# A change to a kernel

A Trainium2 kernel in raw Bass. Each change is traced through the code before it is run; then its result is given, and at the end why.

## The inputs

From the reference program:

~~~python
D_MODEL = 1024
BATCH = 1
SEQ = 512
DEPTH = 1
FOX_HEADS = 4
FOX_HEAD_DIM = D_MODEL // 16
RET_HEADS = 4
RET_HEAD_DIM = D_MODEL // 16
GDN_HEADS = 4
GDN_HEAD_DIM = D_MODEL // 8
FOX_WIDTH = FOX_HEADS * FOX_HEAD_DIM
RET_WIDTH = RET_HEADS * RET_HEAD_DIM
GDN_WIDTH = GDN_HEADS * GDN_HEAD_DIM
D_MIX = FOX_WIDTH + RET_WIDTH + GDN_WIDTH
Q_BLOCK = 128
RET_CHUNK = 128
GDN_CHUNK = 64
CONV_WIDTH = 4
RET_ANGLE_BASE = 10000.0
N_GROUPS = 4
EXPERTS_PER_GROUP = 8
TOP_K_EXPERTS = 2
EXPERT_FF = D_MODEL // 4
NORM_EPS = 1e-6
IN_SPLITS = (FOX_WIDTH, FOX_WIDTH, FOX_WIDTH, FOX_HEADS,
             RET_WIDTH, RET_WIDTH, RET_WIDTH, RET_WIDTH,
             GDN_WIDTH, GDN_WIDTH, GDN_WIDTH, GDN_WIDTH, GDN_HEADS, GDN_HEADS)
D_IN = sum(IN_SPLITS)
kernel_name = "hybrid_fox_retnet_gdn_hmoe"
F32 = jnp.float32
~~~

The reference program's inputs, by name, type and shape:

~~~text
x: float32 [1, 512, 1024]
norm1_w: float32 [1, 1024]
w_in: float32 [1, 1024, 3852]
fox_forget_bias: float32 [1, 4]
gdn_conv_w: float32 [1, 4, 1536]
gdn_a_log: float32 [1, 4]
gdn_dt_bias: float32 [1, 4]
gdn_norm_w: float32 [1, 128]
w_out: float32 [1, 1024, 1024]
norm2_w: float32 [1, 1024]
router_group_w: float32 [1, 1024, 4]
router_group_b: float32 [1, 4]
router_expert_w: float32 [1, 1024, 32]
router_expert_b: float32 [1, 4, 8]
expert_w1: float32 [1, 4, 8, 1024, 256]
expert_w3: float32 [1, 4, 8, 1024, 256]
expert_w2: float32 [1, 4, 8, 256, 1024]
final_norm_w: float32 [1024]
~~~

## The kernel

This version passes the check below. Parts that the changes do not touch are left out, as marked.

~~~python
from contextlib import ExitStack
import math
import numpy as np
import concourse.bass as bass
from concourse import mybir
F32 = mybir.dt.float32
F32R = mybir.dt.float32r
BF16 = mybir.dt.bfloat16
I32 = mybir.dt.int32
U32 = mybir.dt.uint32
ACT = mybir.ActivationFunctionType
ALU = mybir.AluOpType
AX_X = mybir.AxisListType.X
P = 128
# ... lines 15 to 19 left out
NH = 4
# ... lines 21 to 30 left out
LEVELS = 6
HB = P // 2
# ... lines 33 to 41 left out
GIDX = {g[1]: i for i, g in enumerate(GROUPS)}
# ... lines 43 to 53 left out
for _g, (_n, _i, _parts, _, _, _, _kind) in enumerate(GRANULES):
# ... lines 55 to 68 left out
for _i in range(LEVELS):
    AFTER[18 + _i].append(("lv", 0, _i))
# ... lines 71 to 73 left out
for _i in range(LEVELS - 1):
    AFTER[25 + _i].append(("lv", 1, _i))
AFTER[26].append(("silu",))
AFTER[29] += [("lv", 1, LEVELS - 1), ("fin", 1)]
FOX = [(u // T, u % T) for u in range(NH // 2 * T)]
# ... lines 79 to 82 left out
RS = {0: (0, 0), 1: (0, 2), 3: (2, 0), 4: (2, 2)}
RO = {2: (0, 1), 5: (2,), 6: (3,)}
MT = [4, 5, 6, 7, 2, 3]
PW = [S - j * P for j in range(T)]
POFF = [sum(PW[:j]) for j in range(T)]
def tensor_orders():
    a, b = [("par",)], [("xT", t, i) for t in range(T) for i in range(2)]
    for g in range(GR_IN):
        if g % 2 == 0:
            kind = GROUPS[g // 2][0]
            a += [("y", g // 2, n) for n in range(T if kind == "n" else 2)]
        for task in AFTER[g]:
            if task[0] == "vt":
                b.append(task)
            elif task[0] == "gcum":
                b.append(task)
            elif task[0] in ("ss", "ssT"):
                b.append(task)
            elif task[0] == "kt":
                b.append(task)
            elif task[0] == "prep":
                b += [(n, task[1]) for n in ("bB", "KK", "QK")]
            elif task[0] == "xt":
# ... lines 106 to 114 stand in the diff
                    b += [("wT", t), ("u0", t)]
    b += [("rT", i) for i in range(4)]
    for k in range(KSTEPS):
        if k < NFOX:
            a += [("fS", k, i) for i in range(2)]
        if 1 <= k <= NFOX:
            a += [("fT", k - 1, i) for i in range(2)]
        if k >= 2:
            a.append(("fO", k - 2))
        if k in WS:
            b.append(("wS", WS[k]))
        if k in OO:
            b.append(("o", OO[k]))
            if OO[k] < T - 1:
                b.append(("Sp", OO[k]))
        if k in RS:
            n, j0 = RS[k]
            b += [("rS", n + i, j) for j in (j0, j0 + 1) for i in range(2)]
        for n in RO.get(k, ()):
            b.append(("rO", n))
    b += [("mT", c) for c in MT]
    for n in range(NOUT):
        a += [("y", NIN + n, t) for t in range(T)]
# ... lines 138 to 154 left out
for _name, _n in [("ident", P), ("eps", 1), ("eps128", 1), ("ones", P), ("iota", CAP), ("tok1", T), ("thr", 8),
                  ("desc", NE), ("gdesc", NG), ("rankm", P), ("tri", P), ("strict", P), ("negmask", P), ("nM1", HB), ("id64", HB),
                  ("cos", T * 32), ("sin", T * 32), ("nM", (LEVELS - 1) * HB), ("dm", NH * S)]:
# ... lines 158 to 161 left out
def constant_table():
# ... lines 163 to 167 left out
    row, col = r[:, None], r[None, :]
    put("tri", row <= col)
    put("rankm", row < col)
    put("ident", row == col)
# ... lines 172 to 175 left out
    blk = row // HB * HB + np.arange(HB)[None, :]
    put("nM1", -((row % 2 == 0) & (blk == row + 1)).astype(np.float32))
    put("id64", row == blk)
    lv = []
    for n in range(LEVELS - 1):
        b = 2 << n
        lv.append(-((row // (2 * b) == blk // (2 * b)) & (row % (2 * b) >= b) & (blk % (2 * b) < b)).astype(np.float32))
    put("nM", np.stack(lv, 1))
# ... lines 184 to 202 left out
def build(nc, consts, x, n1w, w_in, foxb, convw, alog, dtb, gnw, w_out, n2w, rgw, rgb, rew, reb,
# ... lines 204 to 216 left out
    with ExitStack() as ctx:
        def at(name, shape, offset, dt=F32):
            return nc.alloc_sbuf_tensor_at(name, shape, dt, offset=BASE + offset)
        def sem(name):
            return ctx.enter_context(nc.semaphore(name))
        arena = ctx.enter_context(nc.sbuf_tensor("arena", [P, (229344 - BASE) // 4 - 16], F32))
        CT = at("CT", [P, NCONST], C0)
        def const(name, *dims):
            a, n = CONST[name]
            v = CT[:, a:a + n]
            return v if not dims else v.rearrange(dims[0], **dims[1])
        tri, ident, strict = const("tri"), const("ident"), const("strict")
        maskb = const("negmask").bitcast(BF16)
        ones, eps = const("ones"), const("eps")
        nM = const("nM", "p (l n) -> p l n", dict(l=LEVELS - 1))
        id64 = const("id64")
        dm = const("dm", "p (h n) -> p h n", dict(h=NH))
        cosT = const("cos", "p (t n) -> p t n", dict(t=T))
        sinT = const("sin", "p (t n) -> p t n", dict(t=T))
# ... lines 236 to 281 left out
        Nm, Xm, Um, Ym, Dm = (pair(n, i) for i, n in enumerate(("Nm", "Xm", "Um", "Ym", "Dm")))
        two = lambda a: a.rearrange("p (a b) n -> p a b n", a=2)
        gb01 = at("gb01", [P, 2, 2, 2, P], R9 + 12 * KB)
        gB = [gb01[:, 0], gb01[:, 1]] + [mix[:, 2 * i:2 * i + 2, 0:256].rearrange("p a (b n) -> p a b n", b=2) for i in range(2)]
        def compact(a, n):
            return a.rearrange("p h n -> p (h n)")[:, n * NH * HB:(n + 1) * NH * HB].rearrange("p (h n) -> p h n", h=NH)
        Xc, Uc, Yc = [compact(a, 0) for a in Xm], [compact(a, 1) for a in Xm], [compact(a, 0) for a in Ym]
        UP, DN = slice(0, HB), slice(HB, P)
# ... lines 290 to 311 left out
        az, e8, dd, sv, qv, hv = (sml(80 + 32 * i, 32).rearrange("p (t n) -> p t n", t=T) for i in range(6))
        eb, beta, gg, ea = sml(272, 16), sml(288, 16), sml(304, 16), sml(320, 4)
        cum = sml(336, 48)
        _, egc, tl, etl, bgc, sp8 = sml(384, 16), sml(400, 16), sml(416, 16), sml(432, 16), sml(448, 16), sml(464, 32)
        sp8 = sp8.rearrange("p (t n) -> p t n", t=T)
        lf, lfc = sml(496, 16), sml(608, 16)
        rowsG, rowsF = small[0:16, 640:768], small[0:16, 768:896]
        ssk, ssq, rks, br, bgr, etr = (sml(512 + 16 * i, 16) for i in range(6))
        pb = [ctx.enter_context(nc.psum_tensor(f"bank{i}", [P, 512], F32)) for i in range(8)]
        full = [sem(f"full{i}") for i in range(8)]
        free = [sem(f"free{i}") for i in range(8)]
        s_const = sem("s_const"); s_const2 = sem("s_const2"); s_n1 = sem("s_n1"); s_cw = sem("s_cw"); s_par = sem("s_par")
        s_x = [sem(f"s_x{t}") for t in range(T)]
        raw_full = [sem(f"raw_full{i}") for i in range(3)]
        whi_done = sem("whi_done"); wlo_done = sem("wlo_done"); half_used = sem("half_used")
        ssx_done = sem("ssx_done"); xn_done = sem("xn_done"); hhi_done = sem("hhi_done")
        act_self = sem("act_self"); dve_self = sem("dve_self"); pool_self = sem("pool_self")
        tap0_done = sem("tap0_done"); silu_done = sem("silu_done")
        z_in = sem("z_in"); gexp_in = sem("gexp_in"); gexp_done = sem("gexp_done"); gates_done = sem("gates_done")
        cum_done = sem("cum_done"); rows_done = sem("rows_done"); cexp_done = sem("cexp_done")
        vb_done = sem("vb_done"); s_bw = sem("s_bw"); s_cB = sem("s_cB"); s_gB = [sem(f"s_gB{t}") for t in range(T)]; xe_done = sem("xe_done")
        sq_done = sem("sq_done"); root_done = sem("root_done"); ss_read = sem("ss_read"); kt_done = sem("kt_done")
        d_raw = sem("d_raw"); d_exp = sem("d_exp"); ds_ready = sem("ds_ready")
# ... lines 335 to 341 stand in the diff
        s_out = sem("s_out")
        def psum(name):
            return pb[BANK[name][0]]
        def part(a, g):
            n, w = len(GRANULES[g][3]), GRANULES[g][5]
            if n == HK:
                return a[:, :, 0:w]
            return a.rearrange("p c n -> p (c n)")[:, 0:n * w].rearrange("p (c n) -> p c n", c=n)
        def out_chunks(n):
            c0, w = OUTB[n]
            return range(c0 // P, (c0 + w) // P)
        def vb4(name, r=slice(0, P)):
            return psum(name)[r, 0:NH * HB].rearrange("p (h n) -> p h n", h=NH)
        def wait_full(e, name):
            b, n = BANK[name]
            e.wait_ge(full[b], n + 1)
        def wait_read(e, name):
            b, n = BANK[name]
            e.wait_ge(free[b], n + 1)
        def release(ins, name):
            return ins.then_inc(free[BANK[name][0]], 1)
        tcol = {"v0": 8, "v1": 10, "k0": 4, "k1": 6, "q0": 0, "q1": 2}
        CONVN = {"v0": 0, "v1": 2, "k0": 4, "k1": 6, "q0": 8, "q1": 10}
# ... lines 365 to 423 left out
        s_rw = sem("s_rw"); ss2_done = sem("ss2_done"); s_h2d = sem("s_h2d")
        rf_done = sem("rf_done"); one_set = sem("one_set"); pass_done = sem("pass_done"); rw_ready = sem("rw_ready"); lg_used = sem("lg_used"); ssp_done = sem("ssp_done"); ssp_sum = sem("ssp_sum"); r2_done = sem("r2_done")
        rexp_in = sem("rexp_in"); rexp_done = sem("rexp_done")
        m_done = sem("m_done"); route_done = sem("route_done")
        slots_freed = sem("slots_freed")
        w1_full = [sem(f"w1_full{i}") for i in range(4)]
        w3_full = [sem(f"w3_full{i}") for i in range(3)]
        w2_full = [sem(f"w2_full{i}") for i in range(3)]
        sel_ready = sem("sel_ready"); idx_full = sem("idx_full"); idx_ready = sem("idx_ready"); gathered = [sem(f"gathered{i}") for i in range(3)]
        xt_full = sem("xt_full"); xt_ready = sem("xt_ready"); up_full = sem("up_full"); gate_full = sem("gate_full"); sa_ready = sem("sa_ready"); loop_self = sem("loop_self"); next_rank = sem("next_rank"); pool_step = sem("pool_step")
        hid_ready = sem("hid_ready"); ht_full = sem("ht_full"); ht_ready = sem("ht_ready")
        oyA = sem("oyA"); oyB = sem("oyB"); scattered = [sem(f"scattered{i}") for i in range(3)]; s_fn = sem("s_fn")
        s_y = [sem(f"s_y{t}") for t in range(T)]
        s_zero = sem("s_zero"); zero_set = sem("zero_set"); gw_ready = sem("gw_ready"); tok_ready = sem("tok_ready"); rows_half = sem("rows_half"); w1_half = sem("w1_half")
        selt_full = sem("selt_full"); last_full = sem("last_full"); yy_done = sem("yy_done")
        LAST = [(0, 1), (2, 3), (4, 7), (5, 6)]
        acc_done = sem("acc_done")
        ssf_done = sem("ssf_done"); fin_done = sem("fin_done")
# ... lines 442 to 460 left out
        def _(sp):
# ... lines 462 to 465 left out
            sp.dma_start(n1b[:, :], n1w[0:1, :].broadcast_to([P, D])).then_inc(s_n1, 16)
# ... lines 467 to 481 left out
            for dst, src in ((PDT[:, :], dtb[0:1, :].broadcast_to([P, 4])),
                             (PAL[:, :], alog[0:1, :].broadcast_to([P, 4])),
                             (PFB[:, :], foxb[0:1, :].broadcast_to([P, 4])),
                             (PRB[:, 0:NG], rgb[0:1, :].broadcast_to([P, NG])),
                             (PRB[:, NG:], reb.rearrange("a g e -> a (g e)").broadcast_to([P, NE])),
                             (PGN[:, :], gnw[0:1, :].broadcast_to([P, P]))):
# ... lines 488 to 492 left out
            def keys_in():
                for h in range(NH):
                    sp.dma_start(cB8[:, h, :].rearrange("p (t n) -> p t n", t=T),
                                 cbd.ap()[0:1].rearrange("o (t h) p -> o h t p", h=NH)[:, h].broadcast_to([P, T, P])
                                 ).then_inc(s_cB, 16)
            def rows_in(t):
                sp.dma_start(gB[t], cbd.ap()[1:2, NH * t:NH * (t + 1), :].rearrange("o (a b) n -> o a b n", a=2).broadcast_to([P, 2, 2, P])
# ... lines 500 to 583 left out
            sp.dma_start(fnb[:, :], fnw.rearrange("(a d) -> a d", a=1).broadcast_to([P, D])).then_inc(s_fn, 16)
# ... lines 585 to 593 left out
        def _(pe):
            order = {0: list(ORDER_A), 1: list(ORDER_B)}
            def begin(name):
                b, n = BANK[name]
                assert order[b // 4].pop(0) == name, name
                if n:
                    pe.wait_ge(free[b], n)
                return pb[b]
            def end(ins, name):
                ins.then_inc(full[BANK[name][0]], 1)
            def granule(g, ready=None, between=None):
# ... lines 605 to 607 left out
                for b in range(T if kind == "n" else 2):
# ... lines 609 to 611 left out
                    ps = begin(name) if at == 0 else psum(name)
# ... lines 613 to 615 left out
                    for c, kc in enumerate(chunks):
# ... lines 617 to 623 left out
                            o = ps[:, :]
                            terms = ((hi[:, c, ch], hHi[:, kc, :]), (hi[:, c, ch], hLo[:, kc, :]),
                                     (lo[:, c, ch], hHi[:, kc, :]))
                        for i, (l, r) in enumerate(terms):
                            m = pe.matmul(o, l, r, start=(at == 0 and c == 0 and i == 0),
                                          stop=(at == parts - 1 and kc == chunks[-1] and i == 2), skip_group_check=True)
                    if at == parts - 1:
                        end(m, name)
                    if at < parts - 1 and b == (T if kind == "n" else 2) - 1:
                        m.then_inc(half_used, 1)
                    if between is not None:
                        between(b)
            def four(name, f):
                ps = begin(name)
                for h in range(NH):
                    o = ps[:, h * P:(h + 1) * P]
                    m = f(h, o)
                end(m, name)
            def blocks(name, f, parts=(UP, DN)):
                ps = begin(name)
                for h in range(NH):
                    for r in parts:
                        m = f(h, r, ps[r, h * HB:(h + 1) * HB])
# ... lines 647 to 652 stand in the diff
                    pe.wait_ge(silu_done, h + 1)
                    four(k, lambda t, o: pe.transpose(o, vS[h % 2][:, t * P:(t + 1) * P], ident))
                elif k[0] == "gcum":
                    pe.wait_ge(gates_done, 1)
                    ps = begin(k)
                    mm(ps[:, 0:16], tri, gg)
                    mm(ps[:, 16:32], ones, gg)
                    pe.matmul(ps[:, 32:48], tri, lf, start=True, stop=False)
                    pe.matmul(ps[:, 32:48], ones, lfc, start=False, stop=True)
                    mm(ps[0:16, 64:192], gg, tri)
                    pe.matmul(ps[0:16, 192:320], lf, tri, start=True, stop=False)
                    end(pe.matmul(ps[0:16, 192:320], lfc, ones, start=False, stop=True), k)
                elif k[0] == "ss":
                    ps = begin(k)
                    for h in range(NH):
                        pe.wait_ge(sq_done, NH * k[1] + h + 1)
                        m = mm(ps[32 * h:32 * h + 32, :], ones[:, 0:32], nrm[NH * k[1] + h][:, :])
                    end(m, k)
                elif k[0] == "ssT":
                    wait_read(pe, ("ss", k[1]))
                    four(k, lambda t, o: pe.transpose(o, sst[:, t * P:(t + 1) * P], ident))
                elif k[0] == "kt":
                    h = k[1]
                    four(k, lambda t, o: pe.transpose(o, kT[:, h, t * P:(t + 1) * P], ident))
                elif k[0] == "prep":
# ... lines 678 to 711 stand in the diff
                        wait_read(pe, ("Up", t, LEVELS - 1))
                        pe.wait_ge(kt_done, NH)
                        four(("wT", t), lambda h, o: mm(o, kbg[:, t, h, :], Um[i][:, h, :]))
                        four(("u0", t), lambda h, o: mm(o, Um[i][:, h, :], vb[:, t, h, :]))
            pe.wait_ge(s_const, 16)
            pe.wait_ge(s_cw, 16)
            name = ("par",)
            end(pe.transpose(begin(name)[:, 0:48], PW48[:, :], ident[0:48, 0:48]), name)
            def turn_tokens(t):
                pe.wait_ge(xn_done, t + 1)
                for i in range(2):
                    four(("xT", t, i), lambda c, o: pe.transpose(o, X0[:, t, (4 * i + c) * P:(4 * i + c + 1) * P], ident))
            turn_tokens(0)
            turn_tokens(1)
            for g in range(GR_IN):
                granule(g, between=lambda b: turn_tokens(b + 2) if g == 0 and b + 2 < T else None)
                for k in AFTER[g]:
                    task(k)
            for i in range(4):
                src = rq if i < 2 else rk
                pe.wait_ge(rot_done, 1 if i < 2 else 2)
                four(("rT", i), lambda t, o: pe.transpose(o, src[:, t, (i % 2) * P:(i % 2 + 1) * P], ident))
            pe.wait_ge(y_copied, 6)
            for k in range(KSTEPS):
                if k < NFOX:
                    pr, t = FOX[k]
                    w = (t + 1) * P
                    two = [begin(("fS", k, i)) for i in range(2)]
                    for i in range(2):
                        hp = slice(i * HD, (i + 1) * HD)
                        pe.matmul(two[i][:, 0:w], fqT[hp, pr, t * P:(t + 1) * P], fkT[hp, pr, 0:w], start=True, stop=False)
                    for i in range(2):
                        end(pe.matmul(two[i][:, t * P:w], maskb[:, P:2 * P], maskb[:, 0:P], start=False, stop=True), ("fS", k, i))
                if k in WS:
                    n = WS[k]
                    wait_read(pe, ("Sp", n - 1))
                    four(("wS", n), lambda h, o: mm(o, kbg[:, n, h, :], St[:, h, :]))
                if k in OO:
                    n = OO[k]
                    name = ("o", n)
                    ps = begin(name)
# ... lines 753 to 760 left out
                    end(m, name)
                    if n < T - 1:
                        four(("Sp", n), lambda h, o: mm(o, ktail[:, n, h, :], vb[:, n, h, :]))
                if k in RS:
# ... lines 765 to 767 left out
                    for j in (j0, j0 + 1):
                        pair_banks = [begin(("rS", n + i, j)) for i in range(2)]
                        for i in range(2):
                            hp = slice(i * HD, (i + 1) * HD)
                            end(mm(pair_banks[i][:, 0:PW[j]], rkT[hp, n // 2, j * P:(j + 1) * P], rqT[hp, n // 2, j * P:S]),
                                ("rS", n + i, j))
                for n in RO.get(k, ()):
                    name = ("rO", n)
                    ps = begin(name)
# ... lines 777 to 783 left out
                    end(m, name)
                if 1 <= k <= NFOX:
                    pr, t = FOX[k - 1]
                    for i in range(2):
                        name = ("fT", k - 1, i)
                        pe.wait_ge(pf_ready, 2 * k - 1 + i)
                        ps = begin(name)
                        for j in range(t + 1):
                            m = pe.transpose(ps[:, j * P:(j + 1) * P], Pf[(k - 1) % 2][i][:, j * P:(j + 1) * P], ident)
                        end(m, name)
                if k >= 2:
                    pr, t = FOX[k - 2]
# ... lines 796 to 798 left out
                    ps = begin(name)
                    for j in range(t + 1):
                        for i in range(2):
                            h = 2 * pr + i
                            m = pe.matmul(ps[i * HD:(i + 1) * HD, 0:P], fv[:, j, h * HD:(h + 1) * HD], PT[(k - 2) % 2][i][:, j, :],
                                          start=(j == 0), stop=(j == t), skip_group_check=True)
                    end(m, name)
            def attention_tile(b):
                wait_read(pe, ("fO", T + b))
            def turn_mixed(q):
                for c in QUARTERS[q]:
                    if c == 2:
                        pe.wait_ge(mixr_done, 1)
                    elif c >= 4:
                        pe.wait_ge(mixg_done, c - 3)
                    four(("mT", c), lambda t, o: pe.transpose(o, mix[:, t, c * P:(c + 1) * P], ident))
            for q, chunks in enumerate(QUARTERS):
# ... lines 816 to 821 left out
            def turn_x2(n, i):
# ... lines 823 to 825 left out
                four(("hT", c), lambda t, o: pe.transpose(o, x2[:, t, c * P:(c + 1) * P], ident))
            def logits(n, i):
                c = out_chunks(n)[i]
                ps = begin(("lg",)) if c == 0 else psum(("lg",))
# ... lines 830 to 836 left out
            def turn_last(t):
                wait_read(pe, ("y", NIN + NOUT - 1, t))
                for i, c in enumerate((KC - 2, KC - 1)):
                    name = ("hT", c) if t < T - 1 else ("hTl",)
                    ps = begin(name) if t == 0 or (t == T - 1 and i == 0) else psum(name)
                    at = t * P if t < T - 1 else i * P
                    m = pe.transpose(ps[:, at:at + P], x2[:, t, c * P:(c + 1) * P], ident)
                    if t == T - 2 or (t == T - 1 and i == 1):
                        end(m, name)
            def last_logits():
                for name, tiles, chunks in ((("hT", KC - 2), range(T - 1), (KC - 2,)), (("hT", KC - 1), range(T - 1), (KC - 1,)),
                                            (("hTl",), (T - 1,), (KC - 2, KC - 1))):
                    wait_read(pe, name)
                    for c in chunks:
                        for t in tiles:
                            m = pe.matmul(psum(("lg",))[:, t * (NG + NE):(t + 1) * (NG + NE)], x2T[:, c, t * P:(t + 1) * P],
                                          rw[:, c, :], start=False, stop=(c == KC - 1), skip_group_check=True)
                end(m, ("lg",))
            for n in range(1, NOUT):
                some = len(out_chunks(n - 1))
                granule(GR_IN + 2 * n + 2, between=lambda b: turn_x2(n - 1, b) if b < some else None)
                def pieces(b):
                    if b < some:
# ... lines 860 to 865 left out
            idb = ident.bitcast(BF16)
# ... lines 867 to 872 left out
            ps = begin(name)
            for t in range(T):
# ... lines 875 to 877 left out
                if t < T - 1:
                    pe.matmul(ps[:, (t + 1) * NE:T * NE], onesb[:, :],
                              Mb[:, t * NE:(t + 1) * NE].unsqueeze(1).broadcast_to([P, T - 1 - t, NE]),
# ... lines 881 to 884 left out
            end(m, name)
# ... lines 886 to 901 left out
            def turn(U, s, use):
                pe.wait_ge(gathered[s], use * 16 + 16)
                pe.wait_ge(xt_ready, 2 * U + 2)
                for c in range(KC):
                    m = pe.transpose(pb[1 + c // 4][:, (c % 4) * P:(c % 4 + 1) * P], xg[s][:, c * P:(c + 1) * P], ident)
# ... lines 907 to 924 left out
            def unit(p, u):
# ... lines 926 to 939 left out
                if u == PAIRS - 1:
                    pe.wait_ge(idx_ready, U + 2)
                    for t in range(T):
                        m = pe.transpose(pb[0][:, t * P:(t + 1) * P], sel[:, t, :, :].rearrange("p a n -> p (a n)"), ident)
# ... lines 944 to 956 left out
                for c in range(2):
                    m = pe.transpose(pb[4][:, c * P:(c + 1) * P], hid[:, c, :], ident)
# ... lines 959 to 974 left out
            for t in range(T):
                for i, b in enumerate(LAST[t]):
# ... lines 977 to 990 left out
        def _(act):
            cnt = [0]
            def link(ins):
                cnt[0] += 1
                ins.then_inc(act_self, 1)
                act.wait_ge(act_self, cnt[0])
# ... lines 997 to 1005 left out
            def high_part(t):
                for i in range(2):
                    name = ("xT", t, i)
                    wait_full(act, name)
                    act.activation(hHi[:, 4 * i:4 * i + 4, t * P:(t + 1) * P],
                                   psum(name)[:, :].rearrange("p (c n) -> p c n", n=P), ACT.Copy).then_inc(hhi_done, 1)
# ... lines 1012 to 1023 left out
            def evac(n):
                kind, what, _, w = GROUPS[n]
                if kind == "n":
                    for t in range(T):
                        name = ("y", n, t)
                        wait_full(act, name)
                        ps = psum(name)
# ... lines 1031 to 1034 left out
                        elif what == "zb":
                            cp(mix[:, t, GW + 260:D], ps[:, 0:252])
                            i = cp(GAB[:, t, :], ps[:, 252:260])
                        elif what == "za":
                            i = cp(mix[:, t, GW:GW + 260], ps[:, 0:260])
                        elif what == "rg":
# ... lines 1041 to 1046 left out
                elif what in ("fq", "fk"):
                    for b in range(2):
                        name = ("y", n, b)
                        wait_full(act, name)
                        release(act.activation((fqT if what == "fq" else fkT)[:, b, :], psum(name)[:, :], ACT.Copy), name)
                    act.wait_ge(free[BANK[name][0]], BANK[name][1] + 1)
                    act.sem_inc(y_copied, 1)
                else:
                    for b in range(2):
# ... lines 1056 to 1061 left out
                        act.activation(cacc[i % 2][:, :], psum(name)[:, :], ACT.Copy,
# ... lines 1063 to 1079 left out
            def task(k):
                if k[0] == "evac":
                    evac(k[1])
                elif k[0] == "gates":
# ... lines 1084 to 1087 left out
                elif k[0] == "gcum":
# ... lines 1089 to 1092 left out
                elif k[0] == "ssT" and k[1] == 1:
                    act.wait_ge(ss_read, 2)
                    act.activation(rks, ssk, ACT.Sqrt, bias=eps)
                    act.activation(rqs[:, :], ssq, ACT.Sqrt, scale=float(P), bias=const("eps128")).then_inc(root_done, 1)
                elif k[0] == "decx":
# ... lines 1098 to 1102 left out
                elif k[0] == "xt":
                    for t in (2 * k[1], 2 * k[1] + 1):
                        name = ("XT", t)
                        wait_full(act, name)
                        release(act.activation(Xc[t % 2], vb4(name), ACT.Copy), name)
                elif k[0] == "silu":
# ... lines 1109 to 1111 left out
                elif k[0] == "lv" and k[2]:
                    for i in range(2):
                        name = ("UT", 2 * k[1] + i, k[2])
                        wait_full(act, name)
                        if k[2] < LEVELS - 1:
                            release(act.activation(Uc[i], vb4(name), ACT.Copy), name)
                        else:
                            act.activation(Um[i][UP, :, UP], vb4(name, UP), ACT.Copy)
                            release(act.activation(Um[i][DN, :, DN], vb4(name, DN), ACT.Copy), name)
                elif k[0] == "fin":
                    for t in (2 * k[1], 2 * k[1] + 1):
                        for name, dst, sc in ((("wT", t), kbg, -1.0), (("u0", t), vb, 1.0)):
                            wait_full(act, name)
                            j = act.activation(dst[:, t, :, :], psum(name)[:, :].rearrange("p (h n) -> p h n", h=NH),
# ... lines 1126 to 1137 left out
            for i in range(4):
                name = ("rT", i)
                wait_full(act, name)
                release(act.activation((rqT if i < 2 else rkT)[:, i % 2, :], psum(name)[:, :], ACT.Copy), name)
            for k in range(KSTEPS):
                if k < NFOX:
                    pr, t = FOX[k]
# ... lines 1145 to 1152 left out
                if k in OO:
# ... lines 1154 to 1156 left out
                    j = act.activation(kbg[:, n, :, :], psum(name)[:, :].rearrange("p (h n) -> p h n", h=NH), ACT.Copy)
                    release(j, name)
                for n in RO.get(k, ()):
                    name = ("rO", n)
                    wait_full(act, name)
                    j = act.activation(oret[:, :, n * HD:(n + 1) * HD],
                                       psum(name)[:, 0:T * HD].rearrange("p (t n) -> p t n", t=T), ACT.Copy)
                    release(j, name)
                if 1 <= k <= NFOX:
                    pr, t = FOX[k - 1]
                    for i in range(2):
# ... lines 1168 to 1171 left out
                        j = act.activation(PT[(k - 1) % 2][i][:, 0:t + 1, :],
                                           psum(name)[:, 0:(t + 1) * P].rearrange("p (j n) -> p j n", n=P), ACT.Copy)
                        release(j, name)
                if k >= 2:
                    pr, t = FOX[k - 2]
                    name = ("fO", k - 2)
                    wait_full(act, name)
                    act.activation(hHi[:, pr, t * P:(t + 1) * P], psum(name)[:, 0:P], ACT.Copy).then_inc(foxh_done, 1)
# ... lines 1180 to 1184 left out
            for q, chunks in enumerate(QUARTERS[1:]):
                for c in chunks:
                    name = ("mT", c)
                    wait_full(act, name)
                    act.activation(hHi[:, c, :], psum(name)[:, :], ACT.Copy).then_inc(hhi_done, 1)
                weight_high(act, GR_IN + 2 + q)
            weight_high(act, GR_IN + 5)
            def squares_and_columns(n):
                for t in range(T):
# ... lines 1194 to 1197 left out
                    if n == NOUT - 1 and t == T - 2:
                        name = ("hT", KC - 2)
                        wait_full(act, name)
                        release(act.activation(x2T[:, KC - 2, 0:3 * P], psum(name)[:, 0:3 * P], ACT.Copy), name)
                if n == NOUT - 1:
                    act.sem_inc(ssp_done, 1)
                for c in () if n == NOUT - 1 else out_chunks(n):
                    name = ("hT", c)
                    wait_full(act, name)
                    release(act.activation(x2T[:, c, :], psum(name)[:, :], ACT.Copy), name)
# ... lines 1208 to 1248 left out
        def _(pool):
            cnt = [0]
            def link(ins):
                cnt[0] += 1
                ins.then_inc(pool_self, 1)
                pool.wait_ge(pool_self, cnt[0])
# ... lines 1255 to 1258 left out
            def bc(m):
                return m.unsqueeze(1).broadcast_to([P, NH, P])
            weight_low(0)
            weight_low(1)
            def task(k):
                if k[0] == "prep":
# ... lines 1265 to 1267 left out
                    if t >= 2:
                        wait_read(pool, ("Up", t - 2, LEVELS - 1))
# ... lines 1270 to 1273 left out
                elif k == ("decx", 0):
                    masked(0)
                    masked(1)
                elif k == ("evac", GIDX["rv"]):
                    rotary(rq, 1)
                elif k == ("evac", GIDX["za"]):
# ... lines 1280 to 1285 left out
            def rotary(r, n):
# ... lines 1287 to 1289 left out
                co = cosT.unsqueeze(2).broadcast_to([P, T, NH, 32])
                si = sinT.unsqueeze(2).broadcast_to([P, T, NH, 32])
                if n == 2:
                    pool.wait_ge(rot_done, 1)
# ... lines 1294 to 1298 left out
                pool.tensor_tensor(t2, rtmp[2][:, :, :, :], rtmp[3][:, :, :, :], ALU.add).then_inc(rot_done, 1)
# ... lines 1300 to 1317 left out
            for g in range(GR_IN, GR - 2):
                weight_low(g + 2)
                if g == GR_IN + 2:
                    pool.wait_ge(s_rw, 48)
                    pool.tensor_tensor(rw[:, :, :], rw[:, :, :], n2p[:, :].unsqueeze(2).broadcast_to([P, KC, NG + NE]),
# ... lines 1323 to 1359 left out
        def _(dve):
            cnt = [0]
            def link(ins):
                cnt[0] += 1
                ins.then_inc(dve_self, 1)
                dve.wait_ge(dve_self, cnt[0])
            def v4(name):
                return psum(name)[:, :].rearrange("p (h n) -> p h n", h=NH)
            dve.memset(rs[0:1, 0:1], 1.0).then_inc(one_set, 1)
            dve.memset(zt[:, :], 0.0).then_inc(zero_set, 1)
            for i in range(2):
                dve.memset(Um[i][DN, :, UP], 0.0)
# ... lines 1372 to 1379 left out
            def token_low(t):
                for i in range(2):
# ... lines 1382 to 1385 left out
                    j = dve.tensor_tensor(hLo[:, cs, tk], psum(name)[:, :].rearrange("p (c n) -> p c n", n=P),
# ... lines 1387 to 1396 left out
            def evac(n):
# ... lines 1398 to 1400 left out
                for b in range(2):
# ... lines 1402 to 1406 left out
                    for s in (1, 2, 3):
                        j = dve.scalar_tensor_tensor(out=a[:, s:S], in0=psum(name)[:, 0:S - s],
# ... lines 1409 to 1413 left out
            def gates():
# ... lines 1415 to 1417 left out
                dtv = PDT[:, :].unsqueeze(1).broadcast_to([P, T, 4])
                fbv = PFB[:, :].unsqueeze(1).broadcast_to([P, T, 4])
# ... lines 1420 to 1437 left out
                link(dve.tensor_tensor(t3(gg), sp8[:, :, 0:4], ea.unsqueeze(1).broadcast_to([P, T, 4]), ALU.mult))
# ... lines 1439 to 1444 left out
            def task(k):
                if k[0] == "evac":
                    evac(k[1])
                elif k[0] == "gates":
                    gates()
                elif k[0] == "gcum":
                    wait_full(dve, k)
                    dve.tensor_copy(cum, psum(k)[:, 0:48]).then_inc(cum_done, 1)
                    dve.tensor_copy(rowsG, psum(k)[0:16, 64:192])
                    dve.tensor_scalar(rowsF, psum(k)[0:16, 192:320], -float(HD ** 0.5), None, ALU.mult).then_inc(rows_done, 1)
# ... lines 1455 to 1460 left out
                elif k[0] == "vt":
# ... lines 1462 to 1464 left out
                    bv = beta.rearrange("p (t n) -> p t n", t=T)[:, :, h:h + 1].broadcast_to([P, T, P])
# ... lines 1466 to 1468 left out
                elif k[0] == "ss":
# ... lines 1470 to 1472 left out
                    release(dve.tensor_copy(sst[:, :], psum(k)[:, :]), k)
                elif k[0] == "ssT":
                    wait_full(dve, k)
                    cols = psum(k)[:, :].rearrange("p (t h n) -> p t h n", h=NH, n=32)[:, :, :, 0]
# ... lines 1477 to 1479 left out
                    if k[1]:
# ... lines 1481 to 1483 left out
                        dve.tensor_tensor(br, beta, rks, ALU.mult)
# ... lines 1485 to 1487 left out
                elif k[0] == "ktv":
# ... lines 1489 to 1493 left out
                    f = lambda a: a.rearrange("p (t n) -> p t n", t=T)[:, :, h:h + 1].broadcast_to([P, T, P])
# ... lines 1495 to 1498 left out
                elif k[0] == "dec":
# ... lines 1500 to 1503 left out
                                              cum[:, 4 * t + h:4 * t + h + 1], 0.0, ALU.subtract, ALU.min)
                    j.then_inc(d_raw, 1)
                elif k[0] == "prep":
                    t = k[1]
                    i = t % 2
                    dve.wait_ge(ds_ready, t + 1)
                    wait_full(dve, ("KK", t))
                    for h in range(NH):
                        j = dve.scalar_tensor_tensor(out=Nm[i][:, h, :], in0=psum(("KK", t))[:, h * P:(h + 1) * P],
                                                     scalar=rks[:, 4 * t + h:4 * t + h + 1], in1=Ym[i][:, h, :],
                                                     op0=ALU.mult, op1=ALU.mult)
                    release(j, ("KK", t))
                    b, n = BANK[("KK", t)]
                    dve.wait_ge(free[b], n + 1)
                    wait_full(dve, ("bB", t))
                    release(dve.tensor_tensor(Nm[i][:, :, :], Nm[i][:, :, :], v4(("bB", t)), ALU.mult), ("bB", t))
                    dve.wait_ge(di_ready, t + 1)
                    wait_full(dve, ("QK", t))
                    for h in range(NH):
                        j = dve.scalar_tensor_tensor(out=attnT[:, t, h, :], in0=psum(("QK", t))[:, h * P:(h + 1) * P],
                                                     scalar=rks[:, 4 * t + h:4 * t + h + 1], in1=Dm[i][:, h, :],
                                                     op0=ALU.mult, op1=ALU.mult)
# ... lines 1526 to 1534 stand in the diff
                    if lv < LEVELS - 1:
                        mask = nM[:, lv, :].unsqueeze(1).broadcast_to([P, NH, HB])
                        for op, out, in1 in (("Y", Yc, [mask, mask]), ("Xp", Xc, Xc)):
                            for i in range(2):
                                name = (op, 2 * pr + i, lv)
                                wait_full(dve, name)
                                release(dve.tensor_tensor(out[i], vb4(name), in1[i], ALU.mult if op == "Y" else ALU.add), name)
                    else:
                        for i in range(2):
                            name = ("Y", 2 * pr + i, lv)
                            wait_full(dve, name)
                            release(dve.tensor_scalar(Yc[i][DN, :, :], vb4(name, DN), -1.0, None, ALU.mult), name)
                        for i in range(2):
                            name = ("Up", 2 * pr + i, lv)
                            wait_full(dve, name)
                            release(dve.tensor_copy(Um[i][UP, :, DN], vb4(name, UP)), name)
            for g in range(GR_IN):
                for k in AFTER[g]:
                    task(k)
            for k in range(KSTEPS):
                if k < NFOX:
                    pr, t = FOX[k]
                    w = (t + 1) * P
                    for i in range(2):
# ... lines 1559 to 1561 left out
                        if u == 0:
                            dve.wait_ge(s_cB, 16 * NH)
                            dve.wait_ge(rot_done, 2)
                        if k >= 2:
                            dve.wait_ge(pe_ready, u - 3)
                        j = dve.tensor_tensor_reduce(out=Sx[k % 2][i][:, 0:w], in0=psum(name)[:, 0:w], in1=cB8[:, 2 * pr + i, 0:w],
# ... lines 1568 to 1578 left out
                if k in OO and OO[k] < T - 1:
# ... lines 1580 to 1584 left out
                    else:
                        for h in range(NH):
                            j = dve.scalar_tensor_tensor(out=St[:, h, :], in0=St[:, h, :],
                                                         scalar=egl[:, 4 * n + h:4 * n + h + 1],
                                                         in1=psum(name)[:, h * P:(h + 1) * P],
                                                         op0=ALU.mult, op1=ALU.add)
                    release(j, name)
                if k in RS:
                    n0, j0 = RS[k]
                    for jj in (j0, j0 + 1):
                        for n in (n0, n0 + 1):
# ... lines 1596 to 1599 left out
                            release(dve.tensor_tensor(retP[n % 2][:, POFF[jj]:POFF[jj] + PW[jj]], psum(name)[:, 0:PW[jj]],
# ... lines 1601 to 1605 left out
                if k < NFOX:
                    pr, t = FOX[k]
# ... lines 1608 to 1614 left out
                if k >= 2:
                    pr, t = FOX[k - 2]
# ... lines 1617 to 1619 left out
                    release(dve.tensor_tensor(hLo[:, pr, tk], psum(name)[:, 0:P], hHi[:, pr, tk].bitcast(F32), ALU.subtract), name)
# ... lines 1621 to 1640 left out
            def low_part(c):
                name = ("mT", c)
                dve.wait_ge(hhi_done, 2 * T + MT.index(c) + 1)
                release(dve.tensor_tensor(hLo[:, c, :], psum(name)[:, :], hHi[:, c, :].bitcast(F32), ALU.subtract), name)
# ... lines 1645 to 1660 left out
            dve.tensor_copy(rankb[:, :], const("rankm"))
            dve.tensor_copy(onesb[:, :], ones)
            dve.wait_ge(s_x2, 16 * T)
            for n in range(NOUT):
                for t in range(T):
# ... lines 1666 to 1668 left out
                    release(dve.tensor_tensor(xs, psum(name)[:, 0:OUTB[n][1]], xs, ALU.add), name)
# ... lines 1670 to 1673 left out
            release(dve.tensor_copy(x2T[:, KC - 1, 0:3 * P], psum(name)[:, 0:3 * P]), name)
            name = ("hTl",)
            wait_full(dve, name)
            release(dve.tensor_copy(x2T[:, KC - 2:, 3 * P:], psum(name)[:, 0:2 * P].rearrange("p (c n) -> p c n", n=P)), name)
# ... lines 1678 to 1684 left out
            for t in range(T):
                j = dve.scalar_tensor_tensor(out=LG[:, t, :], in0=psum(name)[:, t * (NG + NE):(t + 1) * (NG + NE)],
                                             scalar=r2[:, t:t + 1], in1=PRB[:, :], op0=ALU.mult, op1=ALU.add)
            link(j)
            def top(src, desc, mx_, one, scratch, n):
                b = lambda a: a.unsqueeze(2).broadcast_to([P, T, n])
                link(dve.tensor_reduce(mx_, src, AX_X, ALU.max))
                link(dve.tensor_tensor(scratch, src, b(mx_), ALU.is_equal))
                link(dve.tensor_tensor(scratch, scratch, desc.unsqueeze(1).broadcast_to([P, T, n]), ALU.mult))
# ... lines 1694 to 1696 left out
            top(gl, const("gdesc"), gm, goh, ge, NG)
            dve.tensor_tensor(gd, gl, gm.unsqueeze(2).broadcast_to([P, T, NG]), ALU.subtract).then_inc(rexp_in, 1)
            link(dve.tensor_scalar(pen, goh, -1.0, -NEG, ALU.add, ALU.mult))
            link(dve.tensor_tensor(ml.rearrange("p t (g e) -> p t g e", g=NG), el.rearrange("p t (g e) -> p t g e", g=NG),
                                   pen.unsqueeze(3).broadcast_to([P, T, NG, EG]), ALU.add))
            top(ml, const("desc"), m1, oh1, t32, NE)
            link(dve.scalar_tensor_tensor(out=ml, in0=oh1, scalar=3 * NEG, in1=ml, op0=ALU.mult, op1=ALU.add))
            top(ml, const("desc"), m2, oh2, t32, NE)
# ... lines 1705 to 1710 left out
            link(dve.tensor_tensor(rank, psum(name)[:, 0:T * NE].rearrange("p (t n) -> p t n", t=T), t32, ALU.add))
            def token_columns():
                dve.tensor_copy(TG[:, :, :, 1], r2.unsqueeze(2).broadcast_to([P, T, PAIRS]))
                b1 = const("tok1").unsqueeze(2).broadcast_to([P, T, NE])
# ... lines 1715 to 1718 left out
            def passes_needed():
                link(dve.tensor_reduce(cmax, psum(("rank",))[:, T * NE:(T + 1) * NE], AX_X, ALU.max))
                link(dve.tensor_scalar(t8, const("thr"), cmax, None, ALU.is_lt))
# ... lines 1722 to 1732 left out
            def gate_columns():
                h1, h2 = (a.rearrange("p t (a u) -> p t a u", a=2) for a in (oh1, oh2))
                g0, g1 = (g.unsqueeze(2).broadcast_to([P, T, PAIRS]) for g in (gate0, gate1))
# ... lines 1736 to 1741 left out
            def one_hots(U, q, rows=sel):
# ... lines 1743 to 1746 left out
                it = const("iota").unsqueeze(1).broadcast_to([P, 2 * T, CAP]).rearrange("p (t e) n -> p t e n", t=T)
                dve.tensor_tensor(rows[:, :, :, :], it, ev.broadcast_to([P, T, 2, CAP]), ALU.is_equal).then_inc(sel_ready, 1)
# ... lines 1749 to 1758 left out
            def turned(U):
                dve.wait_ge(xt_full, U + 2)
                dve.wait_ge(up_full, U + 1)
                dve.tensor_tensor(xT[:, 4:8, :], pb[2][:, :].rearrange("p (c n) -> p c n", n=P),
                                  n2p[:, 4:8].unsqueeze(2).broadcast_to([P, HK, P]), ALU.mult).then_inc(xt_ready, 1)
# ... lines 1764 to 1766 left out
            def unit(p, u):
# ... lines 1768 to 1786 left out
                for i, done in enumerate((oyA, oyB)):
# ... lines 1788 to 1823 left out
            for t in range(T):
# ... lines 1825 to 1830 left out
                for i, b in enumerate(LAST[t]):
# ... lines 1832 to 1841 left out
def kernel(**inputs):
# ... lines 1843 to 1857 left out
    for i, (shape, dtype) in enumerate(_OUTS):
# ... lines 1859 to 1863 left out
~~~

## The check

Each version is built for the chip and then run in the instruction-level simulator with its race detector on. The run must end, and the outputs must be finite and agree with the reference within bounds. A version can fail by a data race, a semaphore race, a deadlock, NaN or inf, wrong values, a read of memory that it has not written, or a refusal by the build. The simulator fills memory that was never written with NaN and refuses most reads of bytes that still belong to an earlier tile.

## Change 1, to the kernel above

~~~diff
--- before.py
+++ after.py
@@ -106,9 +106,8 @@
                 b += [("XT", 2 * task[1]), ("XT", 2 * task[1] + 1)]
             elif task[0] == "lv":
                 _, pr, lv = task
-                b += [("Y", 2 * pr, lv), ("Y", 2 * pr + 1, lv)]
-                if lv:
-                    b += [("UT", 2 * pr, lv), ("UT", 2 * pr + 1, lv)]
+                y, u = ([(n, 2 * pr, lv), (n, 2 * pr + 1, lv)] for n in ("Y", "UT"))
+                b += y if lv == 0 else y + u if lv == LEVELS - 1 else u + y
                 b += [("Xp" if lv < LEVELS - 1 else "Up", 2 * pr + i, lv) for i in range(2)]
             elif task[0] == "fin":
                 for t in (2 * task[1], 2 * task[1] + 1):
@@ -335,7 +334,7 @@
         di_ready = sem("di_ready"); qg_ready = sem("qg_ready")
         uinit = sem("uinit")
         y_copied = sem("y_copied")
-        rot_done = sem("rot_done")
+        rot_done = sem("rot_done"); diag_done = sem("diag_done")
         sx_ready = sem("sx_ready"); pe_ready = sem("pe_ready"); pf_ready = sem("pf_ready"); foxh_done = sem("foxh_done")
         zg_done = sem("zg_done"); sqr_done = sem("sqr_done"); ssr_done = sem("ssr_done"); rtr_done = sem("rtr_done")
         mixr_done = sem("mixr_done"); mixg_done = sem("mixg_done"); rk_done = sem("rk_done"); silu2_done = sem("silu2_done"); s_x2 = sem("s_x2in")
@@ -647,6 +646,30 @@
                 end(m, name)
             def mm(o, l, r):
                 return pe.matmul(o, l, r, start=True, stop=True)
+            HALVES = (UP, DN)
+            diagonals = [0]
+            def crossed(names, f, to_rows):
+                def some(i, across):
+                    for q in range(NH // 2):
+                        for b in range(2):
+                            e = 1 - b if across else b
+                            h, u = 2 * q + e, 2 * q + b
+                            ps = psum(names[i])
+                            o = ps[HALVES[b], h * HB:(h + 1) * HB] if to_rows else ps[HALVES[e], u * HB:(u + 1) * HB]
+                            m = f(i, h, u, HALVES[b], HALVES[e], o)
+                    return m
+                for i in range(2):
+                    begin(names[i])
+                    some(i, False).then_inc(diag_done, 1)
+                for i in range(2):
+                    diagonals[0] += 1
+                    pe.wait_ge(diag_done, diagonals[0])
+                    end(some(i, True), names[i])
+            def turned_pairs(name, a):
+                ps = begin(name)
+                for q in range(NH // 2):
+                    m = pe.transpose(ps[:, q * P:(q + 1) * P], a[:, 2 * q:2 * q + 2, :].rearrange("p b n -> p (b n)"), ident)
+                end(m, name)
             def task(k):
                 if k[0] == "vt":
                     h = k[1]
@@ -678,34 +701,39 @@
                     t = k[1]
                     tk = slice(t * P, (t + 1) * P)
                     pe.wait_ge(rk_done, 1)
-                    four(("bB", t), lambda h, o: mm(o, br[:, 4 * t + h:4 * t + h + 1].broadcast_to([P, P]), ident))
+                    four(("bB", t), lambda h, o: pe.transpose(o, br[:, 4 * t + h:4 * t + h + 1].broadcast_to([P, P]), ident))
                     four(("KK", t), lambda h, o: mm(o, kT[:, h, tk], kT[:, h, tk]))
                     four(("QK", t), lambda h, o: mm(o, kT[:, h, tk], qT[:, h, tk]))
                 elif k[0] == "xt":
                     for t in (2 * k[1], 2 * k[1] + 1):
                         pe.wait_ge(uinit, t + 1)
-                        blocks(("XT", t), lambda h, r, o: mm(o, Uc[t % 2][r, h, :], id64[r, :]))
+                        turned_pairs(("XT", t), Uc[t % 2])
                 elif k[0] == "lv":
                     _, pr, lv = k
                     for i in range(2):
                         t = 2 * pr + i
                         wait_read(pe, ("Xp", t, lv - 1) if lv else ("XT", t))
-                        if lv < LEVELS - 1:
-                            blocks(("Y", t, lv), lambda h, r, o: mm(o, Nm[i][r, h, r], Xc[i][r, h, :]))
-                        else:
+                        if lv == LEVELS - 1:
                             blocks(("Y", t, lv), lambda h, r, o: mm(o, Nm[i][UP, h, DN], Xc[i][UP, h, :]), (DN,))
-                    if lv:
-                        for i in range(2):
-                            blocks(("UT", 2 * pr + i, lv), lambda h, r, o: mm(o, Xc[i][r, h, :], id64[r, :]))
+                        elif lv:
+                            turned_pairs(("UT", t, lv), Xc[i])
+                    for i in range(2):
+                        t = 2 * pr + i
+                        if lv == LEVELS - 1:
+                            blocks(("UT", t, lv), lambda h, r, o: mm(o, Xc[i][r, h, :], id64[r, :]))
+                    if lv < LEVELS - 1:
+                        crossed([("Y", 2 * pr + i, lv) for i in range(2)],
+                                lambda i, h, u, b, e, o: mm(o, Nm[i][b, h, b], Xc[i][b, h, :]), False)
                     for i in range(2):
                         t = 2 * pr + i
                         wait_read(pe, ("Y", t, lv))
                         if lv:
                             wait_read(pe, ("UT", t, lv))
-                        if lv < LEVELS - 1:
-                            blocks(("Xp", t, lv), lambda h, r, o: mm(o, Uc[i][r, h, :], Yc[i][r, h, :]))
-                        else:
+                        if lv == LEVELS - 1:
                             blocks(("Up", t, lv), lambda h, r, o: mm(o, Yc[i][DN, h, :], Um[i][DN, h, DN]), (UP,))
+                    if lv < LEVELS - 1:
+                        crossed([("Xp", 2 * pr + i, lv) for i in range(2)],
+                                lambda i, h, u, b, e, o: mm(o, Uc[i][e, u, :], Yc[i][e, u, :]), True)
                 elif k[0] == "fin":
                     for i in range(2):
                         t = 2 * k[1] + i
@@ -1526,9 +1554,11 @@
                     release(j, ("QK", t))
                     b, n = BANK[("bB", t)]
                     dve.wait_ge(free[b], n + 1)
-                    half = lambda m, r: m[r, :].unsqueeze(1).broadcast_to([HB, NH, HB])
-                    dve.tensor_tensor(Yc[i][UP, :, :], Nm[i][UP, :, UP], half(const("nM1"), UP), ALU.mult)
-                    link(dve.tensor_tensor(Yc[i][DN, :, :], Nm[i][DN, :, DN], half(const("nM1"), DN), ALU.mult))
+                    for e, to in enumerate((UP, DN)):
+                        for c, r in enumerate((UP, DN)):
+                            j = dve.tensor_tensor(Yc[i][to, c::2, :], Nm[i][r, e::2, r],
+                                                  const("nM1")[r, :].unsqueeze(1).broadcast_to([HB, NH // 2, HB]), ALU.mult)
+                    link(j)
                     dve.tensor_tensor(Uc[i], Yc[i], id64.unsqueeze(1).broadcast_to([P, NH, HB]), ALU.add).then_inc(uinit, 1)
                 elif k[0] == "lv":
                     _, pr, lv = k
~~~

### Trace

1. Hunks in order.
- `tensor_orders`: for 0 < lv < 5 the bank order becomes UT, Y, Xp; lv 0 and lv 5 keep theirs.
- New semaphore `diag_done`.
- New PE helpers `crossed` (two banks, a diagonal and an across pass of 64×64 matmuls) and `turned_pairs` (two 128×128 transposes into columns 0:256).
- "bB" becomes `pe.transpose` of a broadcast `br` column; "XT" and middle "UT" use `turned_pairs`; "Y" and "Xp" for lv < 5 use `crossed`.
- DVE "prep": four `tensor_tensor` write `Yc[i][to, c::2, :]` from `Nm[i][r, e::2, r]` and `nM1[r]`.

2. Does `begin`'s assert `order[b // 4].pop(0) == name` hold? lv 0: Y0, Y1 (`crossed`), then Xp0, Xp1; the list gives y, Xp. lv 3: UT0, UT1 in the first loop, then Y, Xp; the list gives u + y, Xp. lv 5: Y, then UT by `blocks`, then Up; the list gives y + u, Up. All match.

3. Banks. BANK is built in left-out lines; the test below takes a rotation over banks 4..7 along list b. A middle level takes slots s..s+5: UT0, UT1, Y0, Y1, Xp0, Xp1. Xp0 and Xp1 reuse the UT banks, released by ACT's `release(act.activation(Uc[i], vb4(name), ACT.Copy), name)`, which PE has already awaited in `wait_read(pe, ("UT", t, lv))`. The next level's UT0 reuses Y0's bank (read, awaited), its Y0 reuses Xp0's bank, awaited by `wait_read(pe, ("Xp", t, lv - 1) ...)`. `crossed` begins both banks before ending either. At lv 0, Y1's bank was last used four names earlier, by a name that ended before. Its reader does not need Y0, so no cycle forms.

4. `diag_done`. Each call increments twice and waits on running counts: first call 1, 2; second 3, 4; there are 2 pairs × 5 levels × 2 calls = 20 calls, last waits 39, 40. Can the wait for 1 be met by a different increment? Both increments sit on PE matmuls, and the Trainium skill, "TensorE: Matmul & The Clock Gate", states that matmuls start and end in program order. Value 1 is therefore the i = 0 diagonal's. The last matmul of `some(i, False)` carries only `diag_done`; that of `some(i, True)` only `full`.

5. Row tiles in one bank. The Trainium skill, "PSUM — Partial Sum Buffer", says two PE writes from different row tiles of one tiling mode into one bank × quadrant collide if nothing orders them. Y (`to_rows` False): operands at rows b, output at partitions e. Diagonal pass: b = e, so UP rows write partitions 0:64, DN rows write 64:128. Across pass: UP rows write 64:128, DN rows 0:64. Within a pass the quadrants differ. Between passes the same quadrants change row tile, and `pe.wait_ge(diag_done, diagonals[0])` separates them. Xp (`to_rows` True): operands at rows e, output at b, same pattern. Across pass of bank 0 can overlap only bank 1 work. Every matmul has `start=True, stop=True`, so cleared written-bits lose nothing.

6. Coverage. Y, q = 0: diagonal writes (UP, u 0), (DN, u 1); across writes b = 0: (DN, u 0), b = 1: (UP, u 1). q = 1 fills u 2, 3. All of `[0:128, 0:256]` is written before `vb4` reads it. Xp: (b, h = 2q + e) takes all four pairs as well. `turned_pairs` writes columns 0:128 and 128:256 on all partitions.

7. Layouts. Call A the layout [half b, head h] and B the layout [half e, slot 2q + b] holding block b of head 2q + e. `turned_pairs` input has element (b·64 + i, e·64 + j); output is at partition e·64 + j, column q·128 + b·64 + i. So A turns into B with each block transposed, and B into A.
- DVE init: `Yc[to = e, c::2]` slot 2q + c takes `Nm[r = c, e::2, r]`, head 2q + e, block c: layout B. `id64[p, j]` is 1 at j = p mod 64 on both halves, so `Uc` = Yc + I is in B.
- XT turns B into A: `Xc` in A.
- Y: `Nm[b, h, b]`, `Xc[b, h]` in A, output to (e, u): B. `nM` depends on row // (2b) against blk // (2b) with 2b ≤ 64 and blk in the row's own half, so it is equal on both halves; the mask is right in B.
- UT turns `Xc` (A) into `Uc` (B). Xp reads `Uc[e, u]`, `Yc[e, u]`, writes (b, h): A, added to `Xc`.
- lv 5 reads `Xc` in A and rewrites `Yc[DN]` by head; `Up` reads it by head.
The values agree.

8. Moved reads. `turned_pairs(("UT", t, lv), Xc[i])` follows `wait_read` of Xp(t, lv−1), released by the DVE write of `Xc`. ACT's overwrite of `Uc[i]` now comes earlier: it waits on UT full, which follows that same wait, which follows the Xp matmuls that read `Uc`. The DVE write of `Xc` waits on Xp full, later in PE order than the UT and Y reads. DVE's write of `Yc` waits on Y full, after the previous Xp. These close.

9. "bB". `br` is a [128, 1] fp32 column broadcast to [128, 128] with step 0. The old `mm(o, br_b, ident)` gives out[m, n] = br[n]; the transpose gives the same. Output fp32 into an fp32 bank, dtype matches. The operand had this pattern before as a matmul input. On a step-0 operand in transpose mode the Trainium skill does not say. `a[:, 2q:2q+2, :]` merges to 128 contiguous elements, since `compact` is contiguous.

10. DVE init, operand partitions. The four trips (e, c):
- (0, 0): out UP, inputs UP.
- (0, 1): out at partition 0, both inputs at 64.
- (1, 0): out at 64, inputs at 0.
- (1, 1): all at 64.
The two SBUF inputs share a start partition in each, which meets the back end's check in the Trainium skill, "VectorE: DVE Perf Modes"; its hold model counts the output's start quadrant separately from the inputs'. So a shifted output is a described form, though this 64-partition shift is new here. Strided `c::2` steps 128 elements inside the row. The four outputs are disjoint; their sources `Nm` lie after the wait on `free` of "bB". `Nm`, `Ym`: `Yc` overlays `Ym[i]`, last read in the KK ops, already awaited as before.

11. `link(j)` sits on the fourth op only; the add then reads all of `Yc`. The earlier three precede it on the strict-FIFO DVE queue, and the wait is on the completion of the last of them; the removed block had no other wait.

12. Weighing. No order, count, coverage or layout fault appears. The remaining exposure is a build refusal of the partition-shifted DVE output or the step-0 transpose. The riskiest new access is the across pass writing the quadrants the diagonal pass wrote from the other row tile, closed by `pe.wait_ge(diag_done, diagonals[0])`. The forecast is a pass.

Verdict before the run: it passes the check (chance of passing: 77 in 100).

### Result

The version passed the check. It also gave the right result on a Trainium2 chip.

## Why change 1 passed

A near version failed with a data race:

~~~text
PsumBankConflict: PSUM bank conflict (core 0): PE WRITE(bank5) and the earlier PE WRITE(bank5) both use PSUM bank 5, partitions 64-95, and nothing orders them: the earlier instruction is PE instruction #742 and engine PE is only synchronized with PE instructions through #740. PSUM collision: two Tensor Engine matmuls from different row tiles (stationary operands at SBUF partitions 64 and 0, tiling mode 64x64) write the same PSUM bank quadrant (partitions 64-127 and 64-127) without ordering. The PE array runs different row tiles of one tiling mode concurrently; on trn2 this is NRT error 1004 (PSUM_COLLISION) at 4 or more fp32 columns per matmul and silently wrong sums at 1-2 columns.
[cut]
~~~

From that version to this one:

~~~diff
--- before.py
+++ after.py
@@ -335,5 +335,5 @@
         uinit = sem("uinit")
         y_copied = sem("y_copied")
-        rot_done = sem("rot_done")
+        rot_done = sem("rot_done"); diag_done = sem("diag_done")
         sx_ready = sem("sx_ready"); pe_ready = sem("pe_ready"); pf_ready = sem("pf_ready"); foxh_done = sem("foxh_done")
         zg_done = sem("zg_done"); sqr_done = sem("sqr_done"); ssr_done = sem("ssr_done"); rtr_done = sem("rtr_done")
@@ -648,12 +648,22 @@
                 return pe.matmul(o, l, r, start=True, stop=True)
             HALVES = (UP, DN)
-            CROSSED = [(q, b, i) for q in range(NH // 2) for b, i in ((0, 0), (1, 1), (0, 1), (1, 0))]
-            def crossed(name, f, to_rows):
-                ps = begin(name)
-                for q, b, i in CROSSED:
-                    h, u = 2 * q + i, 2 * q + b
-                    o = ps[HALVES[b], h * HB:(h + 1) * HB] if to_rows else ps[HALVES[i], u * HB:(u + 1) * HB]
-                    m = f(h, u, HALVES[b], HALVES[i], o)
-                end(m, name)
+            diagonals = [0]
+            def crossed(names, f, to_rows):
+                def some(i, across):
+                    for q in range(NH // 2):
+                        for b in range(2):
+                            e = 1 - b if across else b
+                            h, u = 2 * q + e, 2 * q + b
+                            ps = psum(names[i])
+                            o = ps[HALVES[b], h * HB:(h + 1) * HB] if to_rows else ps[HALVES[e], u * HB:(u + 1) * HB]
+                            m = f(i, h, u, HALVES[b], HALVES[e], o)
+                    return m
+                for i in range(2):
+                    begin(names[i])
+                    some(i, False).then_inc(diag_done, 1)
+                for i in range(2):
+                    diagonals[0] += 1
+                    pe.wait_ge(diag_done, diagonals[0])
+                    end(some(i, True), names[i])
             def turned_pairs(name, a):
                 ps = begin(name)
@@ -712,6 +722,7 @@
                         if lv == LEVELS - 1:
                             blocks(("UT", t, lv), lambda h, r, o: mm(o, Xc[i][r, h, :], id64[r, :]))
-                        else:
-                            crossed(("Y", t, lv), lambda h, u, b, e, o: mm(o, Nm[i][b, h, b], Xc[i][b, h, :]), False)
+                    if lv < LEVELS - 1:
+                        crossed([("Y", 2 * pr + i, lv) for i in range(2)],
+                                lambda i, h, u, b, e, o: mm(o, Nm[i][b, h, b], Xc[i][b, h, :]), False)
                     for i in range(2):
                         t = 2 * pr + i
@@ -719,8 +730,9 @@
                         if lv:
                             wait_read(pe, ("UT", t, lv))
-                        if lv < LEVELS - 1:
-                            crossed(("Xp", t, lv), lambda h, u, b, e, o: mm(o, Uc[i][e, u, :], Yc[i][e, u, :]), True)
-                        else:
+                        if lv == LEVELS - 1:
                             blocks(("Up", t, lv), lambda h, r, o: mm(o, Yc[i][DN, h, :], Um[i][DN, h, DN]), (UP,))
+                    if lv < LEVELS - 1:
+                        crossed([("Xp", 2 * pr + i, lv) for i in range(2)],
+                                lambda i, h, u, b, e, o: mm(o, Uc[i][e, u, :], Yc[i][e, u, :]), True)
                 elif k[0] == "fin":
                     for i in range(2):
~~~

The weakest place is `crossed`, where each bank receives 64×64 matmuls from both row tiles. The Trainium skill, "PSUM — Partial Sum Buffer", states the rule, and the message repeats it: two TensorE writes from different row tiles of one tiling mode into one bank × quadrant collide unless software orders them.

The near version issued the pairs (0, 0), (1, 1), (0, 1), (1, 0) of `CROSSED` into one bank with no wait. For "Y", pair (1, 1) has operands at partition 64 and writes partitions 64:128; the next, (0, 1), has operands at partition 0 and writes the same partitions. That fits the message: "stationary operands at SBUF partitions 64 and 0", bank 5, partitions 64-127, earlier instruction #742, engine synchronized only through #740. The message names no code line, so this pair is likely, not certain.

This version splits the work by pass. In `some(i, False)` the operand half equals the output half, as in the earlier `blocks` calls, so the two tiles write different quadrants; in `some(i, True)` the halves are swapped and again disjoint. Between the passes stands `pe.wait_ge(diag_done, diagonals[0])`, met by the increment on the last diagonal matmul of that bank. Matmuls end in program order, so the count covers all four. The chip run gave the right result.

The trace in hindsight. Step 5 decided it: the across pass rewrites the diagonal pass's quadrants from the other row tile, and `pe.wait_ge(diag_done, diagonals[0])` orders them. The count in step 4 holds: 2 × 5 × 2 = 20 calls, 40 increments. Step 3 rested on left-out lines: it assumed a rotation over banks 4..7. Step 7 took `blocks`-style layouts from the printed code and matches it. The result settles the doubts of steps 9 and 10: the build accepted the step-0 `pe.transpose` of `br` and the DVE writes whose output starts 64 partitions from the inputs, and the chip gave the right result with both.

To carry over. When a change makes 64-row matmuls write a PSUM half other than the half their operands start in, list operand start partition and output partitions for each matmul of a bank. Wherever two row tiles of one tiling mode write the same bank quadrant, look for a semaphore wait on the earlier matmul's completion or an explicit drain between them, since queue order does not separate them.
